# Two gated attention layers, the first restricted to 128 selected keys

A Trainium2 kernel in Tile, and a series of changes to it. Each change is traced through the code, then its result is given.

The kernel walks a list of `units`, each a quarter of a weight tile of 128 columns (80 for `idx`). Slot by slot it loads weights by DMA, splits a later unit into high and low F32R parts, and issues one unit's matmuls on PE. Later steps such as norms, rotary products, softmax and gates are put into `hooks` for following slots. In layer 0 the DVE also works through `fill`, which picks the top 128 keys and writes `mask`; its last call sets `A.open`, and only then may `attend` run for layer 0. PE and SP follow code order throughout, while Activation, DVE and Pool do so only until slot 46; Tile's tags and dependencies order the rest.

## The inputs

The reference program's inputs, by name, type and shape:

~~~text
x: float32 [1, 512, 2048]
a_norm: float32 [1, 2048]
a_w_in: float32 [1, 2048, 6224]
a_q_norm: float32 [1, 128]
a_k_norm: float32 [1, 128]
a_w_out: float32 [1, 2048, 2048]
b_norm: float32 [1, 2048]
b_w_in: float32 [1, 2048, 5120]
b_q_norm: float32 [1, 128]
b_k_norm: float32 [1, 128]
b_w_out: float32 [1, 2048, 2048]
c_norm: float32 [0, 2048]
c_w_in: float32 [0, 2048, 12288]
c_gn: float32 [0, 4096]
c_w_out: float32 [0, 4096, 2048]
d_norm: float32 [0, 2048]
d_w_in: float32 [0, 2048, 8208]
d_f_bias: float32 [0, 16]
d_q_norm: float32 [0, 128]
d_k_norm: float32 [0, 128]
d_w_out: float32 [0, 2048, 2048]
~~~

## The kernel

This version passes the check below.

~~~python
from contextlib import ExitStack
from types import SimpleNamespace
import numpy as np
import concourse.bass as bass
import concourse.tile as tile
from concourse import mybir
from concourse.masks import make_identity
F32 = mybir.dt.float32
F32R = mybir.dt.float32r
BF = mybir.dt.bfloat16
AF = mybir.ActivationFunctionType
OP = mybir.AluOpType
PSUM = bass.MemoryType.PSUM
DRAM = bass.MemoryType.DRAM
P = 128
T = 512
D = 2048
KT = D // P
NQ = T // P
HEADS = 16
GROUP = 4
IDXH = 16
KEEP = 128
EPS = 1e-6
NEG = -1e30
GONE = -3e38
BASE = {1: 0, 0: 2, 2: 3, 3: 6}
QOFF = {qt: b * P for qt, b in BASE.items()}
BANK = {3: (0, 0), 2: (1, 0), 0: (1, 384), 1: (2, 0)}
BLK = 32
class Tile:
    def __init__(self, name, src, X, done, cols=P, t0=0, single=False):
        self.name, self.src, self.X, self.done, self.cols, self.t0 = name, src, X, done, cols, t0
        self.single = single
        self.raw = [None] * 4
        self.cut = [None] * 4
        self.z = None
class Paced:
    def __init__(self, engine, per_column):
        self.engine, self.per_column, self.until = engine, per_column, 0.0
    def __getattr__(self, name):
        f = getattr(self.engine, name)
        def issue(out, *args, **kw):
            n = int(np.prod(out.shape[1:])) if name != "max" else int(np.prod(args[0].shape[1:]))
            self.until += 0.07 + self.per_column * n
            return f(out, *args, **kw)
        return issue
    def slot(self, t):
        self.until = max(self.until, t)
class Layer:
    def __init__(self, L, w, wo, X, qg, kg):
        self.L, self.w, self.wo, self.X, self.qg, self.kg = L, w, wo, X, qg, kg
        self.q, self.sc, self.g, self.B, self.V, self.K = {}, {}, {}, {}, {}, {}
        self.qslot = {}
        self.head = 0
        self.slot = -10
        self.open = True
def build(tc, a):
    nc = tc.nc
    ctx = ExitStack()
    pool = lambda name, bufs=1, **k: ctx.enter_context(tc.tile_pool(name=name, bufs=bufs, **k))
    cp = pool("const")
    ap = pool("acts")
    bp = pool("branch")
    wp = pool("weights")
    kp = pool("work")
    dp = pool("dram", space=DRAM)
    pp = pool("psum", space=PSUM)
    E = mybir.EngineType
    ctx.enter_context(tc.manual_schedule(engines={E.PE, E.SP}))
    opening = ExitStack()
    opening.enter_context(tc.manual_schedule(engines={E.Activation, E.DVE, E.Pool}))
    def t512(tag, name, dt=F32, bufs=None, p=None, cols=T):
        return (p or kp).tile([P, cols], dt, tag=tag, name=name, **({"bufs": bufs} if bufs else {}))
    def tmp(name):
        return t512("t", name, bufs=5)
    def small(tag, name, bufs=2):
        return kp.tile([P, NQ], F32, tag=tag, name=name, bufs=bufs)
    def ps(tag, name, bufs):
        return pp.tile([P, T], F32, tag=tag, name=name, bufs=bufs)
    pss = lambda name: ps("s", name, 3)
    psm = lambda name: ps("sm", name, 1)
    units = []
    hooks = {}
    fill = []
    now = [0]
    SPLIT = 2
    def later(k, f, first=False):
        fs = hooks.setdefault(now[0] + k, [])
        fs.insert(0 if first else len(fs), f)
    def at(slot, f):
        hooks.setdefault(slot, []).append(f)
    OPENING = 46
    SLOT, SPARE, LAG = 2.6, 0.5, 1.0
    dve, gps = Paced(nc.vector, 1.05e-3), Paced(nc.gpsimd, 2.1e-3)
    loads = []
    def plan_loads():
        seen = {}
        for i, (t, q) in enumerate(units):
            key = (t.name, q if t.single else q // 2)
            if key not in seen:
                seen[key] = len(loads)
                loads.append([t, q, 1 if t.single else 2, i])
            loads[seen[key]][3] = i
    RAW = 3
    issued = [0]
    def load(upto, most=99):
        while most and issued[0] < len(loads) and (issued[0] < RAW or loads[issued[0] - RAW][3] <= upto):
            t, q, m, _ = loads[issued[0]]
            raw = wp.tile([P, 4 * m, t.cols], F32, tag="raw", name=f"raw_{t.name}_{q}", bufs=RAW)
            src = t.src.rearrange("p (k n) -> p k n", n=t.cols)
            nc.sync.dma_start(raw, src[:, 4 * q:4 * (q + m)])
            for k in range(m):
                t.raw[q + k] = raw[:, 4 * k:4 * k + 4]
            issued[0] += 1
            most -= 1
    def split(i):
        if i >= len(units):
            return
        t, q = units[i]
        hi = wp.tile([P, 4, t.cols], F32R, tag="whi", name=f"whi_{t.name}_{q}", bufs=3)
        lo = wp.tile([P, 4, t.cols], F32R, tag="wlo", name=f"wlo_{t.name}_{q}", bufs=3)
        r = t.raw[q]
        nc.scalar.copy(hi, r)
        behind = dve.until > (now[0] + LAG) * SLOT and gps.until < now[0] * SLOT + 0.5
        eng = gps if fill or behind else dve
        eng.tensor_tensor(lo, r, hi.bitcast(F32), op=OP.subtract)
        t.cut[q] = (hi, lo)
    def products(i):
        t, q = units[i]
        if q == 0:
            t.z = ps("pj", f"z_{t.name}", 3)
        hi, lo = t.cut[q]
        o = t.z[:t.cols, :T - t.t0]
        for k in range(4):
            kt = 4 * q + k
            xh, xl = (x[:, t.t0:] for x in t.X[kt])
            nc.tensor.matmul(o, lhsT=hi[:, k], rhs=xh, start=kt == 0, stop=False)
            nc.tensor.matmul(o, lhsT=hi[:, k], rhs=xl, start=False, stop=False)
            nc.tensor.matmul(o, lhsT=lo[:, k], rhs=xh, start=False, stop=kt == KT - 1)
        if q == 3:
            t.done(t.z)
    def add(t, quarters=range(4)):
        units.extend((t, q) for q in quarters)
    gains = cp.tile([P, 2 * KT + 4], F32, name="gains")
    ident = cp.tile([P, P], F32, name="ident")
    make_identity(nc, ident)
    ones = cp.tile([P, 1], F32, name="ones")
    dve.memset(ones, 1.0)
    ones_bf = cp.tile([P, 1], BF, name="ones_bf")
    dve.memset(ones_bf, 1.0)
    mhalf = cp.tile([P, NQ], F32, name="mhalf")
    dve.memset(mhalf, -0.5)
    cos = cp.tile([P, T], F32, name="cos")
    sin = cp.tile([P, T], F32, name="sin")
    mask = cp.tile([P, 1280], BF, name="mask")
    def colsum(sq, name):
        t = psm(name)
        for j in range(NQ):
            nc.tensor.matmul(t[:, j:j + 1], lhsT=sq[:, j * P:(j + 1) * P], rhs=ones, start=True, stop=True)
        return t[:, :NQ]
    def bcast(col, name):
        t = psm(name)
        for j in range(NQ):
            nc.tensor.transpose(t[:, j * P:(j + 1) * P], col[:, j:j + 1].to_broadcast([P, P]), ident)
        return t
    def cut_hi(hi, src):
        nc.scalar.copy(hi, src)
    def cut_lo(lo, src, hi):
        dve.tensor_tensor(lo, src, hi.bitcast(F32), op=OP.subtract)
    def layer_stats(Y, ssum):
        L = Y.L
        s = colsum(ssum, f"ss{L}")
        def columns():
            ms = small("ms", f"ms{L}", 1)
            dve.tensor_scalar(ms, s, 1.0 / D, EPS, op0=OP.mult, op1=OP.add)
            Y.rc = small("rc", f"rc{L}", 1)
            gps.tensor_tensor(Y.rc, ms, mhalf, op=OP.pow)
            Y.ce = small("ce", f"ce{L}", 1)
            dve.tensor_scalar(Y.ce, ms, EPS, None, op0=OP.mult)
            Y.cq = small("cq", f"cq{L}", 1)
            dve.tensor_scalar(Y.cq, ms, EPS * P, None, op0=OP.mult)
        def rows():
            b = bcast(Y.rc, f"rb{L}")
            def keep():
                Y.rstd = cp.tile([P, T], F32, tag="rstd", name=f"rstd{L}")
                nc.scalar.copy(Y.rstd, b)
            later(1, keep)
        later(1, columns)
        later(2, rows)
    def rope(z, g, name):
        t1 = tmp(f"t1_{name}")
        t2 = tmp(f"t2_{name}")
        dve.scalar_tensor_tensor(t1, z, g, cos, op0=OP.mult, op1=OP.mult)
        for o, i in ((0, 64), (64, 0)):
            dve.scalar_tensor_tensor(t2[o:o + 64], z[i:i + 64], g[i:i + 64], sin[i:i + 64],
                                           op0=OP.mult, op1=OP.mult)
        (dve if fill else gps).tensor_tensor(t1, t1, t2, op=OP.add)
        return t1
    def square(z, name):
        sq = t512("sq", f"sq_{name}", bufs=1)
        nc.scalar.activation(sq, z, AF.Square)
        return sq
    class Norm:
        def __init__(self, z, name):
            self.name = name
            self.sq = square(z, name)
            self.b = [t512(f"b{i}", f"b{i}_{name}", BF, bufs=1) for i in range(3)]
            nc.scalar.copy(self.b[0], self.sq)
        def middle(self):
            eng = dve if fill else gps
            eng.tensor_tensor(self.sq, self.sq, self.b[0], op=OP.subtract)
            nc.scalar.copy(self.b[1], self.sq)
            eng.tensor_tensor(self.b[2], self.sq, self.b[1], op=OP.subtract)
        def sums(self):
            t = psm(f"cs_{self.name}")
            for j in range(NQ):
                for i in range(3):
                    nc.tensor.matmul(t[:, j:j + 1], lhsT=self.b[i][:, j * P:(j + 1) * P], rhs=ones_bf,
                                     start=i == 0, stop=i == 2)
            return t[:, :NQ]
    def k_tile(Y, g):
        n = f"k{Y.L}_{g}"
        early = Y.L == 0 and g == 1
        v = SimpleNamespace()
        def s1():
            v.n = Norm(v.z, n)
            v.r = rope(v.z, Y.kg, n)
        def s2():
            v.n.middle()
        def s2b():
            v.s = v.n.sums()
        def s3():
            u = small("u", f"u_{n}")
            dve.scalar_tensor_tensor(u, v.s, 1.0 / P, Y.ce, op0=OP.mult, op1=OP.add)
            v.rk = small("rk", f"rk_{n}", 1)
            gps.tensor_tensor(v.rk, u, mhalf, op=OP.pow)
        def s4():
            v.b = bcast(v.rk, f"b_{n}")
        def s5():
            dve.tensor_tensor(v.r, v.r, v.b, op=OP.mult)
            p, th, tl = (bp, "bh15", "bl15") if early else (kp, "kh", "kl")
            kh = t512(th, f"kh_{n}", F32R, p=p)
            kl = t512(tl, f"kl_{n}", F32R, p=p)
            cut_hi(kh, v.r)
            Y.K[g] = (kh, kl)
        def s6():
            cut_lo(Y.K[g][1], v.r, Y.K[g][0])
        def done(z):
            v.z = z
            for k, f in ((1, s1), (2, s2), (3, s2b), (4, s3), (5, s4), (6, s5), (7, s6)):
                later(k, f)
        add(Tile(n, Y.w[16 + g], Y.X, done))
    def v_tile(Y, g):
        n = f"v{Y.L}_{g}"
        early = Y.L == 0 and g == 1
        v = SimpleNamespace()
        def s1():
            v.t = tmp(f"vt_{n}")
            dve.tensor_tensor(v.t, v.z, Y.rstd, op=OP.mult)
        def s2():
            v.p = psm(f"tv_{n}")
            for j in range(NQ):
                nc.tensor.transpose(v.p[:, j * P:(j + 1) * P], v.t[:, j * P:(j + 1) * P], ident)
        def s3():
            p, th, tl = (bp, "bh14", "bl14") if early else (kp, "vh", "vl")
            vh = t512(th, f"vh_{n}", F32R, p=p)
            vl = t512(tl, f"vl_{n}", F32R, p=p)
            cut_hi(vh, v.p)
            cut_lo(vl, v.p, vh)
            Y.V[g] = (vh, vl)
        def done(z):
            v.z = z
            for k, f in ((1, s1), (2, s2), (3, s3)):
                later(k, f)
        add(Tile(n, Y.w[20 + g], Y.X, done))
    def q_tile(Y, h):
        n = f"q{Y.L}_{h}"
        early = Y.L == 0 and h < 8
        v = SimpleNamespace()
        def s1():
            v.n = Norm(v.z, n)
            v.r = rope(v.z, Y.qg, n)
        def s2b():
            v.s = v.n.sums()
        def s2():
            v.n.middle()
            p, th, tl = (bp, f"bh{9 - h % 4}", f"bl{9 - h % 4}") if early else (kp, "qh", "ql")
            qh = t512(th, f"qh_{n}", F32R, p=p)
            ql = t512(tl, f"ql_{n}", F32R, p=p)
            cut_hi(qh, v.r)
            cut_lo(ql, v.r, qh)
            Y.q[h] = (qh, ql)
        def s3():
            u = small("u", f"u_{n}")
            dve.tensor_tensor(u, v.s, Y.cq, op=OP.add)
            sc = small("sc", f"sc_{n}", 6)
            gps.tensor_tensor(sc, u, mhalf, op=OP.pow)
            Y.sc[h] = sc
        def done(z):
            v.z = z
            Y.qslot[h] = now[0]
            for k, f in ((1, s1), (2, s2), (3 + early, s2b), (4 + early, s3)):
                later(k, f)
        add(Tile(n, Y.w[h], Y.X, done))
    def g_tile(Y, h):
        n = f"g{Y.L}_{h}"
        early = Y.L == 0 and h < 8
        v = SimpleNamespace()
        def s1():
            v.gz = tmp(f"gz_{n}")
            dve.tensor_tensor(v.gz, v.z, Y.rstd, op=OP.mult)
            v.th = tmp(f"th_{n}")
            nc.scalar.activation(v.th, v.gz, AF.Tanh, scale=0.5)
        def s2():
            if early:
                u = t512(f"b{'hl'[h % 2]}{11 - h % 4 // 2}", f"gu_{n}", p=bp)
            else:
                u = t512("gu", f"gu_{n}", bufs=2)
            dve.scalar_tensor_tensor(u, v.th, 1.0, v.gz, op0=OP.add, op1=OP.mult)
            Y.g[h] = u
        def done(z):
            v.z = z
            later(1, s1)
            later(2, s2)
        add(Tile(n, Y.w[24 + h], Y.X, done))
    QT = (3, 2, 0, 1)
    def attend(Y, h):
        n = f"{Y.L}_{h}"
        qh, ql = Y.q.pop(h)
        kh, kl = Y.K[h // GROUP]
        v = SimpleNamespace()
        banks = [pss(f"s{i}_{n}") for i in range(3)]
        part = {qt: banks[b][:, c:c + (qt + 1) * P] for qt, (b, c) in BANK.items()}
        for qt in QT:
            w = (qt + 1) * P
            tok = slice(qt * P, qt * P + P)
            nc.tensor.matmul(part[qt], lhsT=qh[:, tok], rhs=kh[:, :w], start=True, stop=False)
            nc.tensor.matmul(part[qt], lhsT=qh[:, tok], rhs=kl[:, :w], start=False, stop=False)
            nc.tensor.matmul(part[qt], lhsT=ql[:, tok], rhs=kh[:, :w], start=False, stop=True)
        def soft():
            v.S = t512("S", f"S{n}", cols=1280)
            v.sm = small("sm", f"sm{n}", 1)
            sc = Y.sc.pop(h)
            mx = small("mx", f"mx{n}", 1)
            nb = small("nb", f"nb{n}", 1)
            for qt in QT:
                off, w, c = QOFF[qt], (qt + 1) * P, slice(qt, qt + 1)
                s = v.S[:, off:off + w]
                dve.tensor_tensor_reduce(s, part[qt], mask[:, off:off + w], op0=OP.add, op1=OP.max,
                                               scale=1.0, scalar=GONE, accum_out=mx[:, c])
                dve.scalar_tensor_tensor(nb[:, c], mx[:, c], -1.0, sc[:, c], op0=OP.mult, op1=OP.mult)
                nc.scalar.activation(s, s, AF.Exp, bias=nb[:, c], scale=sc[:, c], accum_out=v.sm[:, c])
        def norm():
            ri = small("ri", f"ri{n}", 1)
            dve.reciprocal(ri, v.sm)
            for qt in QT:
                r = v.S[:, QOFF[qt]:QOFF[qt] + (qt + 1) * P]
                nc.scalar.activation(r, r, AF.Copy, scale=ri[:, qt:qt + 1])
            v.t = t512("ph", f"pt{n}", cols=1280)
        def turn(lo, hi):
            for m in range(lo, hi):
                i, j = divmod(m, 4)
                src = v.S[BLK * i:BLK * i + BLK].rearrange("p (t j a) -> p j t a", j=4, a=BLK)[:, j]
                dst = v.t[BLK * j:BLK * j + BLK].rearrange("p (i t b) -> p i t b", i=4, b=BLK)[:, i]
                dve.transpose(dst, src)
        def cuts(hi, lo):
            if 0 in hi:
                v.ph = t512("S", f"ph{n}", F32R, cols=1280)
                v.pl = t512("pl", f"pl{n}", F32R, cols=1280)
            for i in hi:
                o = slice(640 * i, 640 * i + 640)
                cut_hi(v.ph[:, o], v.t[:, o])
            for i in lo:
                o = slice(640 * i, 640 * i + 640)
                cut_lo(v.pl[:, o], v.t[:, o], v.ph[:, o])
        def pv():
            vh, vl = Y.V[h // GROUP]
            v.o = ps("o", f"o{n}", 1)
            o = v.o.rearrange("p (q i b) -> p q i b", q=NQ, b=BLK)
            hi, lo = (x.rearrange("p (i t b) -> p t i b", i=4, b=BLK) for x in (v.ph, v.pl))
            runs = ((0, slice(0, 3, 2), slice(BASE[0], BASE[2] + 1, 1)),
                    (0, slice(1, 4, 2), slice(BASE[1], BASE[3] + 1, 6)),
                    (1, slice(1, 4), slice(BASE[1] + 1, BASE[3] + 2, 3)),
                    (2, slice(2, 4), slice(BASE[2] + 2, BASE[3] + 3, 3)),
                    (3, slice(3, 4), slice(BASE[3] + 3, BASE[3] + 4)))
            for c, (l, r) in enumerate(((vh, hi), (vl, hi), (vh, lo))):
                for m, (kt, q, t) in enumerate(runs):
                    nc.tensor.matmul(o[:, q], lhsT=l[:, kt * P:kt * P + P], rhs=r[:, t],
                                     start=m == 0 and c == 0, stop=m == 4 and c == 2)
        def gate():
            v.og = tmp(f"og{n}")
            dve.scalar_tensor_tensor(v.og, v.o, 0.5, Y.g.pop(h), op0=OP.mult, op1=OP.mult)
            bh = t512(f"bh{h}", f"bh{n}", F32R, p=bp)
            cut_hi(bh, v.og)
            bl = t512(f"bl{h}", f"bl{n}", F32R, p=bp)
            Y.B[h] = (bh, bl)
        def rest():
            cut_lo(Y.B[h][1], v.og, Y.B[h][0])
        later(1, soft, True)
        for k, f in ((2, norm), (2, lambda: turn(0, 5)), (3, lambda: turn(5, 11)), (4, lambda: turn(11, 16)),
                     (4, lambda: cuts((0, 1), ())), (5, lambda: cuts((), (0, 1))), (7, pv), (8, gate), (9, rest)):
            later(k, f, k == 5)
    def maybe_attend(Y):
        h = Y.head
        if h < HEADS and Y.open and h in Y.qslot and now[0] >= Y.qslot[h] + 4 and now[0] >= Y.slot + 7:
            Y.head, Y.slot = h + 1, now[0]
            attend(Y, h)
    def mixer_tiles(Y):
        for h in range(HEADS):
            if h % GROUP == 0:
                k_tile(Y, h // GROUP)
                v_tile(Y, h // GROUP)
            q_tile(Y, h)
            g_tile(Y, h)
    def out_tiles(Y, evac):
        ts = []
        for n in range(KT):
            ts.append(Tile(f"o{Y.L}_{n}", Y.wo[n], Y.B, lambda z, n=n: evac(n, z), single=n < 3))
        for t in ts[:3]:
            add(t, range(3))
        for t in ts[:3]:
            add(t, (3,))
        for t in ts[3:]:
            add(t)
    X0, X1 = {}, {}
    A = Layer(0, a["w_a"], a["w_ao"], X0, gains[:, 32:33], gains[:, 33:34])
    B = Layer(1, a["w_b"], a["w_bo"], X1, gains[:, 34:35], gains[:, 35:36])
    A.open = False
    xs = [t512(f"b{'hl'[kt % 2]}{kt // 2}", f"x{kt}", p=bp) for kt in range(KT)]
    def take(X, kt, x, g, L):
        xh = t512(f"xh{kt}", f"xh{L}_{kt}", F32R, p=ap)
        xl = t512(f"xl{kt}", f"xl{L}_{kt}", F32R, p=ap)
        nc.scalar.activation(xh, x, AF.Copy, scale=g)
        dve.scalar_tensor_tensor(xl, x, g, xh.bitcast(F32), op0=OP.mult, op1=OP.subtract)
        X[kt] = (xh, xl)
    ssum = t512("S", "ssum0", cols=1280)[:, :T]
    def x_square(kt):
        if kt == 0:
            nc.scalar.activation(ssum, xs[kt], AF.Square)
        else:
            sq = square(xs[kt], f"x{kt}")
            gps.tensor_tensor(ssum, ssum, sq, op=OP.add)
    cosi = t512("bh15", "cosi", p=bp)
    sini = t512("bl15", "sini", p=bp)
    KH = t512("bh14", "KH", F32R, p=bp)
    KL = t512("bl14", "KL", F32R, p=bp)
    wi = t512("bh13", "wi", p=bp)
    wc = t512("bl8", "wc", p=bp)[:, :NQ * IDXH].rearrange("p (j h) -> p j h", h=IDXH)
    acc = {qt: t512(tag, f"acc{qt}", p=bp) for qt, tag in ((1, "bl13"), (2, "bh12"), (3, "bl12"))}
    NI = T - P
    def key_tile():
        v = SimpleNamespace()
        def s1():
            v.k2 = tmp("ki2")
            for o, i in ((0, 32), (32, 0)):
                nc.scalar.copy(v.k2[o:o + 32], v.z[i:i + 32])
            nc.scalar.copy(wi[:16], v.z[64:80])
            v.kr = tmp("kir")
            dve.tensor_tensor(v.kr[:64], v.z[:64], cosi[:64], op=OP.mult)
            dve.tensor_tensor(v.k2[:64], v.k2[:64], sini[:64], op=OP.mult)
            dve.tensor_tensor(v.kr[:64], v.kr[:64], v.k2[:64], op=OP.add)
        def s2():
            for o in (0, 64):
                nc.scalar.copy(KH[o:o + 64], v.kr[:64])
            v.t = psm("wt")
            for j in range(1, NQ):
                nc.tensor.transpose(v.t[:, 16 * j:16 * j + 16], wi[:16, j * P:(j + 1) * P], ident[:16, :16])
        def s3():
            for o in (0, 64):
                dve.tensor_tensor(KL[o:o + 64], v.kr[:64], KH[:64].bitcast(F32), op=OP.subtract)
            dve.tensor_copy(wc[:, 1:], v.t[:, 16:64].rearrange("p (j h) -> p j h", h=16))
        def done(z):
            v.z = z
            for k, f in ((1, s1), (2, s2), (3, s3)):
                later(k, f)
        return Tile("idx", a["w_idx"], X0, done, cols=80, single=True)
    def index_tile(j):
        v = SimpleNamespace()
        def s1():
            v.sw = tmp(f"sw{j}")
            for o, i in ((0, 32), (32, 0), (64, 96), (96, 64)):
                nc.scalar.copy(v.sw[o:o + 32, :NI], v.z[i:i + 32, :NI])
            v.r = tmp(f"qir{j}")
            dve.tensor_tensor(v.r[:, :NI], v.z[:, :NI], cosi[:, P:], op=OP.mult)
        def s2():
            dve.tensor_tensor(v.sw[:, :NI], v.sw[:, :NI], sini[:, P:], op=OP.mult)
            gps.tensor_tensor(v.r[:, :NI], v.r[:, :NI], v.sw[:, :NI], op=OP.add)
        def s3():
            v.Q = []
            for b in range(2):
                s = slice(64 * b, 64 * b + 64)
                Q = t512(f"b{'hl'[b]}{11 - j % 2}", f"Q{2 * j + b}", F32R, p=bp)
                nc.scalar.copy(Q[s, :NI], v.r[s, :NI])
                v.Q.append(Q)
        def s4():
            for b in range(2):
                s = slice(64 * b, 64 * b + 64)
                o = slice(64 - 64 * b, 128 - 64 * b)
                dve.tensor_tensor(v.Q[b][o, :NI], v.r[s, :NI], v.Q[b][s, :NI].bitcast(F32),
                                        op=OP.subtract)
        def score(b):
            v.b = {}
            for qt in (3, 2, 1):
                w = (qt + 1) * P
                S = v.b[qt] = pss(f"is{2 * j + b}_{qt}")
                lt = v.Q[b][:, (qt - 1) * P:qt * P]
                nc.tensor.matmul(S[:, :w], lhsT=lt, rhs=KH[:, :w], start=True, stop=False)
                nc.tensor.matmul(S[:, :w], lhsT=lt, rhs=KL[:, :w], start=False, stop=True)
        def gather(b):
            h = 2 * j + b
            for qt in (3, 2, 1):
                w = (qt + 1) * P
                rel = tmp(f"rel{h}_{qt}")
                c = wc[:, qt, h:h + 1]
                nc.scalar.activation(rel[:, :w], v.b[qt][:, :w], AF.Relu)
                if h == 0:
                    dve.tensor_scalar(acc[qt][:, :w], rel[:, :w], c, None, op0=OP.mult)
                else:
                    dve.scalar_tensor_tensor(acc[qt][:, :w], rel[:, :w], c, acc[qt][:, :w],
                                                   op0=OP.mult, op1=OP.add)
        def done(z):
            v.z = z
            for k, f in ((1, s1), (2, s2), (3, s3), (4, s4), (6, lambda: score(0)),
                         (7, lambda: (gather(0), score(1))), (8, lambda: gather(1))):
                later(k, f)
            if j == IDXH // 2 - 1:
                later(8, scale)
        return Tile(f"qi{j}", a["w_a"][40 + j], X0, done, t0=P, single=j == 0)
    m8 = {}
    def scale():
        for qt in (1, 2, 3):
            m8[qt] = t512(f"b{'hlh'[qt - 1]}{5 - qt // 3}", f"m8_{qt}", p=bp)[:, :8]
        c = small("u", "rc2")
        dve.tensor_scalar(c, A.rc, 1.0 / 32, None, op0=OP.mult)
        for qt in (3, 2, 1):
            w = (qt + 1) * P
            s = acc[qt][:, :w]
            dve.scalar_tensor_tensor(c[:, qt:qt + 1], A.rc[:, qt:qt + 1], 1.0, c[:, qt:qt + 1],
                                           op0=OP.mult, op1=OP.mult)
            dve.scalar_tensor_tensor(s, s, c[:, qt:qt + 1], A.rstd[:, :w], op0=OP.mult, op1=OP.mult)
            d = acc[qt][:, qt * P:w]
            gps.affine_select(d, d, pattern=[[-1, P]], base=0, channel_multiplier=1,
                                    compare_op=OP.is_ge, fill=NEG)
        for r in range(KEEP // 8):
            for qt in (3, 2, 1):
                fill.append(lambda qt=qt: best(qt))
            for qt in (3, 2, 1):
                fill.append(lambda qt=qt: strike(qt))
        for qt in (3, 2, 1):
            fill.append(lambda qt=qt: to_mask(qt))
    def best(qt):
        dve.max(m8[qt], acc[qt][:, :(qt + 1) * P])
    def strike(qt):
        s = acc[qt][:, :(qt + 1) * P]
        dve.match_replace(s, m8[qt], s, GONE)
    def to_mask(qt):
        w = (qt + 1) * P
        dve.tensor_scalar(mask[:, QOFF[qt]:QOFF[qt] + w], acc[qt][:, :w], GONE / 2, NEG,
                                op0=OP.is_gt, op1=OP.mult)
        if qt == 1:
            A.open = True
    def causal(qt):
        w = (qt + 1) * P
        m = mask[:, QOFF[qt]:QOFF[qt] + w]
        nc.gpsimd.memset(m, 0.0)
        gps.affine_select(m, m, pattern=[[-1, w]], base=qt * P, channel_multiplier=1,
                                compare_op=OP.is_ge, fill=NEG)
    h1 = dp.tile([KT, P, T], F32, name="h1")
    ssum1 = []
    def residual(src, n, L):
        res = tmp(f"res{L}_{n}")
        nc.sync.dma_start(res, src[n])
        return res
    res = {}
    def evac0(n, z):
        def s1():
            r = res.pop((0, n))
            dve.tensor_tensor(r, z, r, op=OP.add)
            nc.sync.dma_start(h1[n], r)
            take(X1, n, r, gains[:, KT + n:KT + n + 1], 1)
            if n == 0:
                ssum1.append(t512("S", "ssum1", cols=1280)[:, :T])
                nc.scalar.activation(ssum1[0], r, AF.Square)
            else:
                sq = square(r, f"h{n}")
                gps.tensor_tensor(ssum1[0], ssum1[0], sq, op=OP.add)
        later(1, s1)
        if n == KT - 1:
            later(4, lambda: layer_stats(B, ssum1[0]))
    def evac1(n, z):
        def s1():
            r = res.pop((1, n))
            w = T // 2 if n == KT - 1 else T
            for c in range(0, T, w):
                dve.tensor_tensor(r[:, c:c + w], z[:, c:c + w], r[:, c:c + w], op=OP.add)
                nc.sync.dma_start(a["out"][n][:, c:c + w], r[:, c:c + w])
        later(1, s1)
    first = (key_tile(), index_tile(0))
    for q in range(4):
        for t in first:
            add(t, (q,))
    for j in range(1, IDXH // 2):
        add(index_tile(j))
    mixer_tiles(A)
    first_out = len(units)
    out_tiles(A, evac0)
    second = len(units)
    mixer_tiles(B)
    second_out = len(units)
    out_tiles(B, evac1)
    for L, start, src in ((0, first_out, a["xT"]), (1, second_out, h1)):
        for i in range(start, start + 4 * KT):
            t, q = units[i]
            if q == 2:
                n = int(t.name.split("_")[1])
                at(i, lambda n=n, L=L, src=src: res.__setitem__((L, n), residual(src, n, L)))
    for qt in (1, 2, 3):
        at(first_out + 20 + qt, lambda qt=qt: causal(qt))
    for kt in range(KT):
        at(9 + 7 * kt // 4, lambda kt=kt: x_square(kt))
    at(38, lambda: layer_stats(A, ssum))
    plan_loads()
    def load_x(q):
        for kt in range(4 * q, 4 * q + 4):
            nc.sync.dma_start(xs[kt], a["xT"][kt])
    def take_x(q):
        for kt in range(4 * q, 4 * q + 4):
            take(X0, kt, xs[kt], gains[:, kt:kt + 1], 0)
    idle = t512("bh9", "idle", BF, p=bp)
    dve.memset(idle, 0.0)
    cold = ps("o", "cold", 1)
    for _ in range(9):
        nc.tensor.matmul(cold, lhsT=idle[:, :P], rhs=idle, start=True, stop=True)
    load(-1, 1)
    nc.sync.dma_start(gains, a["gains"])
    load_x(0)
    load(-1, 2)
    load_x(1)
    causal(0)
    split(0)
    take_x(0)
    split(1)
    for i in range(len(units)):
        now[0] = i
        if i == OPENING:
            opening.close()
        dve.slot(i * SLOT)
        gps.slot(i * SLOT)
        if i in (2, 4):
            take_x(i // 2 + 1)
        split(i + SPLIT)
        if i == 0:
            take_x(1)
        if i in (0, 1):
            load(i + SPLIT, 1)
            load_x(i + 2)
        load(i + SPLIT)
        if i == 1:
            for n, t in (("cosi", cosi), ("sini", sini), ("cos", cos), ("sin", sin)):
                nc.sync.dma_start(t, a[n])
        products(i)
        maybe_attend(A if i < second else B)
        pending = hooks.get(i, [])
        while pending:
            pending.pop(0)()
        while fill and dve.until < (i + 1) * SLOT - SPARE:
            fill.pop(0)()
    for i in sorted(k for k in hooks if k >= len(units)):
        now[0] = i
        maybe_attend(B)
        for f in hooks[i]:
            f()
    ctx.close()
def _rope_tables(d, copies):
    inv = 10000.0 ** (-np.arange(0, d, 2, dtype=np.float32) / np.float32(d))
    ang = np.arange(T, dtype=np.float32)[None, :] * inv.astype(np.float32)[:, None]
    c, s = np.cos(ang).astype(np.float32), np.sin(ang).astype(np.float32)
    cos = np.concatenate([c, c] * copies)
    by_source = np.concatenate([s, -s] * copies)
    by_target = np.concatenate([-s, s] * copies)
    return cos, by_source, by_target
def _tiles(w, width=P):
    k, n = w.shape
    return np.ascontiguousarray(
        w.reshape(k // P, P, n // width, width).transpose(2, 1, 0, 3)).reshape(n // width, P, (k // P) * width)
def kernel(**inputs):
    import concourse.bacc as bacc
    from concourse.bass_utils import run_bass_kernel_spmd
    i = {k: np.asarray(v) for k, v in inputs.items()}
    wa = i["a_w_in"][0]
    cos, sin, _ = _rope_tables(128, 1)
    cosi, _, sini = _rope_tables(64, 2)
    gains = np.concatenate([i["a_norm"][0].reshape(KT, P).T, i["b_norm"][0].reshape(KT, P).T,
                            i["a_q_norm"][0][:, None], i["a_k_norm"][0][:, None],
                            i["b_q_norm"][0][:, None], i["b_k_norm"][0][:, None]], axis=1)
    arrays = {
        "xT": np.ascontiguousarray(i["x"][0].T).reshape(KT, P, T),
        "gains": np.ascontiguousarray(gains),
        "w_a": _tiles(wa[:, :6144]),
        "w_idx": _tiles(wa[:, 6144:], 80)[0],
        "w_ao": _tiles(i["a_w_out"][0]),
        "w_b": _tiles(i["b_w_in"][0]),
        "w_bo": _tiles(i["b_w_out"][0]),
        "cos": cos, "sin": sin, "cosi": cosi, "sini": sini,
    }
    nc = bacc.Bacc("TRN2", target_bir_lowering=False, num_devices=1)
    a = {k: nc.dram_tensor(k, v.shape, mybir.dt.from_np(v.dtype), kind="ExternalInput").ap()
         for k, v in arrays.items()}
    a["out"] = nc.dram_tensor("out", (KT, P, T), F32, kind="ExternalOutput").ap()
    with tile.TileContext(nc) as tc:
        build(tc, a)
    r = run_bass_kernel_spmd(nc, [arrays], core_ids=[0])
    out = np.asarray(r.results[0]["out"])
    return np.ascontiguousarray(out.reshape(D, T).T).reshape(1, T, D)
~~~

## The check

Each version is built for the chip and then run in the instruction-level simulator with its race detector on. The run must end, and the outputs must be finite and agree with the reference within bounds. A version can fail by a data race (a PSUM bank conflict among them), a semaphore race, a deadlock, NaN or inf, wrong values, a read of memory that it has not written, or a refusal by the build. The simulator fills memory that was never written with NaN and refuses most reads of bytes that still belong to an earlier tile. Tile gives a tile its slot at its first write; tiles of one tag take their slots in the order in which the code first writes them, while other ready work may be reordered; a deadlock over slots is found when the kernel is built.

## Change 1, to the kernel above

~~~diff
--- before.py
+++ after.py
@@ -285,7 +285,7 @@
             v.s = v.n.sums()
         def s2():
             v.n.middle()
-            p, th, tl = (bp, f"bh{9 - h % 4}", f"bl{9 - h % 4}") if early else (kp, "qh", "ql")
+            p, th, tl = (bp, f"bh{9 - h}", f"bl{9 - h}") if early else (kp, "qh", "ql")
             qh = t512(th, f"qh_{n}", F32R, p=p)
             ql = t512(tl, f"ql_{n}", F32R, p=p)
             cut_hi(qh, v.r)
@@ -305,8 +305,8 @@
         add(Tile(n, Y.w[h], Y.X, done))
     def g_tile(Y, h):
         n = f"g{Y.L}_{h}"
-        early = Y.L == 0 and h < 8
-        v = SimpleNamespace()
+        early = Y.L == 0 and h < 4
+        v = Layer.__new__(Layer)
         def s1():
             v.gz = tmp(f"gz_{n}")
             dve.tensor_tensor(v.gz, v.z, Y.rstd, op=OP.mult)
~~~

The change gives each early query tile its own pair from `bh9`/`bl9` down to `bh2`/`bl2`, and sends the gates of heads 4 to 7 to the tag `gu`. Two things are to be checked: whether `q_tile` and the outputs `Y.B` take `bh2` to `bh5` in an order without a circular wait, and whether the two `gu` slots free up in time for heads 6 and 7.

`scale` in slot 43 puts 16 * 6 + 3 = 99 calls into `fill`. By the charges of `Paced`, the last sets `A.open` in slot 74. So head h, up to head 8, attends in slot 75 + 7h and its `gate` follows eight slots later. Queries 4 and 5 take `bh5` and `bh4` in slots 89 and 97, before outputs 5 and 4 in slots 118 and 111. With `bh3` the order turns: `gate` of head 3 writes `bh0_3` in slot 104, and query 6 wants the tag in slot 105.

`bh3` has one slot. `bh0_3` is kept for the products of `out_tiles`, which begin at unit 196. On PE, in code order, these stand behind `attend` of head 6 in slot 117, which needs `qh_q0_6`, which needs `bh3`. The circle is closed; `bh2` repeats it with output 2 and query 7.

`gu` holds heads 4 and 5 from slots 93 and 101. DVE is free to run head 4's `gate` before head 6's write. Head 7 needs head 5's `gate`, whose `pv` sits on PE behind the stuck `attend`.

Verdict: it deadlocks.

Result: the version deadlocked.

~~~text
DeadlockException: Deadlock detected!
Tile qh_q0_6_3418 (needed by I-3420, InstTensorCopy from kernel.py::168) is waiting for a slot of tag 'bh3' of pool 'branch' (bufs=1); all of that tag's slots are held by bh0_3_3381.
Tile qh_q0_7_3698 (needed by I-3700, InstTensorCopy from kernel.py::168) is waiting for a slot of tag 'bh2' of pool 'branch' (bufs=1); all of that tag's slots are held by bh0_2_3149.
Tile gu_g0_7_3834 (needed by I-3835, InstTensorScalarPtr from kernel.py::46) is waiting for a slot of tag 'gu' of pool 'work' (bufs=2); all of that tag's slots are held by gu_g0_5_3279, gu_g0_6_3541.
Tile whi_v0_2_1_3873 (needed by I-3875, InstTensorCopy from kernel.py::124) is waiting for a slot of tag 'whi' of pool 'weights' (bufs=3); all of that tag's slots are held by whi_k0_2_2_3760, whi_k0_2_3_3785, whi_v0_2_0_3836.
[cut]
~~~

## Change 2, to the kernel above

~~~diff
--- before.py
+++ after.py
@@ -384,9 +384,10 @@
                     (1, slice(1, 4), slice(BASE[1] + 1, BASE[3] + 2, 3)),
                     (2, slice(2, 4), slice(BASE[2] + 2, BASE[3] + 3, 3)),
                     (3, slice(3, 4), slice(BASE[3] + 3, BASE[3] + 4)))
-            for c, (l, r) in enumerate(((vh, hi), (vl, hi), (vh, lo))):
-                for m, (kt, q, t) in enumerate(runs):
-                    nc.tensor.matmul(o[:, q], lhsT=l[:, kt * P:kt * P + P], rhs=r[:, t],
+            for m, (kt, q, t) in enumerate(runs):
+                key = slice(kt * P, kt * P + P)
+                for c, (l, r) in enumerate(((vh, hi), (vh, lo), (vl, hi))):
+                    nc.tensor.matmul(o[:, q], lhsT=l[:, key], rhs=r[:, t],
                                      start=m == 0 and c == 0, stop=m == 4 and c == 2)
         def gate():
             v.og = tmp(f"og{n}")
~~~

The change swaps the two loops in `pv`, so that each run of columns receives its three products in succession, with the `vh`, `lo` product now second. Two things are to be checked: whether the single `start` matmul leaves every later run's columns of `v.o` to be overwritten first and then accumulated, and whether the reordered pairs still add the same three products over all five `runs`.

`v.o` is one [128, 512] FP32 tile, a single bank. `runs` covers query tiles 0 and 2, then 1 and 3, then 1 to 3, then 2 and 3, then 3. `start` is true for `m == 0 and c == 0` alone, still the first of 15 matmuls. The Trainium skill's PSUM page states that such a matmul clears the written bits of the whole bank on the quadrants it writes, here all four, and that PSUM writes land in issue order. Tiles 0 and 2 are overwritten by it and then added to. Tiles 1 and 3 have clear bits when `m` = 1, `c` = 0 arrives, so that product overwrites and sets them. Every later product finds its bits set.

The tuple holds `(vh, hi)`, `(vh, lo)` and `(vl, hi)`: the same three pairs, the last two exchanged. `key` is the old slice `kt * P:kt * P + P`. Each pair meets each of the five runs once, so query tiles 0 to 3 receive 3, 6, 9 and 12 products. `stop` falls on the last matmul. Only the order of FP32 additions differs.

Verdict: it passes the check.

Result: the version passed the check.

## Change 3, on top of change 2

This one passes the check and is taken as given; later changes start from it.

~~~diff
--- before.py
+++ after.py
@@ -66,10 +66,7 @@
     kp = pool("work")
     dp = pool("dram", space=DRAM)
     pp = pool("psum", space=PSUM)
-    E = mybir.EngineType
-    ctx.enter_context(tc.manual_schedule(engines={E.PE, E.SP}))
-    opening = ExitStack()
-    opening.enter_context(tc.manual_schedule(engines={E.Activation, E.DVE, E.Pool}))
+    ctx.enter_context(tc.manual_schedule())
     def t512(tag, name, dt=F32, bufs=None, p=None, cols=T):
         return (p or kp).tile([P, cols], dt, tag=tag, name=name, **({"bufs": bufs} if bufs else {}))
     def tmp(name):
@@ -85,13 +82,11 @@
     fill = []
     now = [0]
     SPLIT = 2
-    def later(k, f, first=False):
-        fs = hooks.setdefault(now[0] + k, [])
-        fs.insert(0 if first else len(fs), f)
+    def later(k, f):
+        hooks.setdefault(now[0] + k, []).append(f)
     def at(slot, f):
         hooks.setdefault(slot, []).append(f)
-    OPENING = 46
-    SLOT, SPARE, LAG = 2.6, 0.5, 1.0
+    SLOT, SPARE, LAG = 2.6, 0.5, 0.4
     dve, gps = Paced(nc.vector, 1.05e-3), Paced(nc.gpsimd, 2.1e-3)
     loads = []
     def plan_loads():
@@ -222,7 +217,7 @@
     def k_tile(Y, g):
         n = f"k{Y.L}_{g}"
         early = Y.L == 0 and g == 1
-        v = SimpleNamespace()
+        v = Layer.__new__(Layer)
         def s1():
             v.n = Norm(v.z, n)
             v.r = rope(v.z, Y.kg, n)
@@ -254,7 +249,7 @@
     def v_tile(Y, g):
         n = f"v{Y.L}_{g}"
         early = Y.L == 0 and g == 1
-        v = SimpleNamespace()
+        v = Layer.__new__(Layer)
         def s1():
             v.t = tmp(f"vt_{n}")
             dve.tensor_tensor(v.t, v.z, Y.rstd, op=OP.mult)
@@ -277,7 +272,7 @@
     def q_tile(Y, h):
         n = f"q{Y.L}_{h}"
         early = Y.L == 0 and h < 8
-        v = SimpleNamespace()
+        v = Layer.__new__(Layer)
         def s1():
             v.n = Norm(v.z, n)
             v.r = rope(v.z, Y.qg, n)
@@ -306,7 +301,7 @@
     def g_tile(Y, h):
         n = f"g{Y.L}_{h}"
         early = Y.L == 0 and h < 8
-        v = SimpleNamespace()
+        v = Layer.__new__(Layer)
         def s1():
             v.gz = tmp(f"gz_{n}")
             dve.tensor_tensor(v.gz, v.z, Y.rstd, op=OP.mult)
@@ -329,7 +324,7 @@
         n = f"{Y.L}_{h}"
         qh, ql = Y.q.pop(h)
         kh, kl = Y.K[h // GROUP]
-        v = SimpleNamespace()
+        v = Layer.__new__(Layer)
         banks = [pss(f"s{i}_{n}") for i in range(3)]
         part = {qt: banks[b][:, c:c + (qt + 1) * P] for qt, (b, c) in BANK.items()}
         for qt in QT:
@@ -364,16 +359,12 @@
                 src = v.S[BLK * i:BLK * i + BLK].rearrange("p (t j a) -> p j t a", j=4, a=BLK)[:, j]
                 dst = v.t[BLK * j:BLK * j + BLK].rearrange("p (i t b) -> p i t b", i=4, b=BLK)[:, i]
                 dve.transpose(dst, src)
-        def cuts(hi, lo):
-            if 0 in hi:
-                v.ph = t512("S", f"ph{n}", F32R, cols=1280)
-                v.pl = t512("pl", f"pl{n}", F32R, cols=1280)
-            for i in hi:
-                o = slice(640 * i, 640 * i + 640)
-                cut_hi(v.ph[:, o], v.t[:, o])
-            for i in lo:
-                o = slice(640 * i, 640 * i + 640)
-                cut_lo(v.pl[:, o], v.t[:, o], v.ph[:, o])
+        def cut():
+            v.ph = t512("S", f"ph{n}", F32R, cols=1280)
+            cut_hi(v.ph, v.t)
+        def cut2():
+            v.pl = t512("pl", f"pl{n}", F32R, cols=1280)
+            cut_lo(v.pl, v.t, v.ph)
         def pv():
             vh, vl = Y.V[h // GROUP]
             v.o = ps("o", f"o{n}", 1)
@@ -398,10 +389,9 @@
             Y.B[h] = (bh, bl)
         def rest():
             cut_lo(Y.B[h][1], v.og, Y.B[h][0])
-        later(1, soft, True)
-        for k, f in ((2, norm), (2, lambda: turn(0, 5)), (3, lambda: turn(5, 11)), (4, lambda: turn(11, 16)),
-                     (4, lambda: cuts((0, 1), ())), (5, lambda: cuts((), (0, 1))), (7, pv), (8, gate), (9, rest)):
-            later(k, f, k == 5)
+        for k, f in ((1, soft), (2, norm), (2, lambda: turn(0, 5)), (3, lambda: turn(5, 10)),
+                     (4, lambda: turn(10, 16)), (5, cut), (6, cut2), (7, pv), (8, gate), (9, rest)):
+            later(k, f)
     def maybe_attend(Y):
         h = Y.head
         if h < HEADS and Y.open and h in Y.qslot and now[0] >= Y.qslot[h] + 4 and now[0] >= Y.slot + 7:
@@ -451,7 +441,7 @@
     acc = {qt: t512(tag, f"acc{qt}", p=bp) for qt, tag in ((1, "bl13"), (2, "bh12"), (3, "bl12"))}
     NI = T - P
     def key_tile():
-        v = SimpleNamespace()
+        v = Layer.__new__(Layer)
         def s1():
             v.k2 = tmp("ki2")
             for o, i in ((0, 32), (32, 0)):
@@ -477,7 +467,7 @@
                 later(k, f)
         return Tile("idx", a["w_idx"], X0, done, cols=80, single=True)
     def index_tile(j):
-        v = SimpleNamespace()
+        v = Layer.__new__(Layer)
         def s1():
             v.sw = tmp(f"sw{j}")
             for o, i in ((0, 32), (32, 0), (64, 96), (96, 64)):
@@ -644,8 +634,6 @@
     split(1)
     for i in range(len(units)):
         now[0] = i
-        if i == OPENING:
-            opening.close()
         dve.slot(i * SLOT)
         gps.slot(i * SLOT)
         if i in (2, 4):
~~~

## Change 4, on top of change 3

~~~diff
--- before.py
+++ after.py
@@ -1,5 +1,4 @@
 from contextlib import ExitStack
-from types import SimpleNamespace
 import numpy as np
 import concourse.bass as bass
 import concourse.tile as tile
@@ -300,7 +299,7 @@
         add(Tile(n, Y.w[h], Y.X, done))
     def g_tile(Y, h):
         n = f"g{Y.L}_{h}"
-        early = Y.L == 0 and h < 8
+        early = Y.L == 0 and h < 4
         v = Layer.__new__(Layer)
         def s1():
             v.gz = tmp(f"gz_{n}")
@@ -309,7 +308,7 @@
             nc.scalar.activation(v.th, v.gz, AF.Tanh, scale=0.5)
         def s2():
             if early:
-                u = t512(f"b{'hl'[h % 2]}{11 - h % 4 // 2}", f"gu_{n}", p=bp)
+                u = t512(f"b{'hl'[h % 2]}{11 - h // 2}", f"gu_{n}", p=bp)
             else:
                 u = t512("gu", f"gu_{n}", bufs=2)
             dve.scalar_tensor_tensor(u, v.th, 1.0, v.gz, op0=OP.add, op1=OP.mult)
~~~

The change sends the gates of layer 0's heads 4 to 7 to the tag `gu`, keeps heads 0 to 3 on `bh11` to `bl10`, and removes the `SimpleNamespace` import. Two things are to be checked: whether `gate` for heads 4 and 5 precedes, in program order, the `gu` writes of heads 6 and 7, and whether no use of `SimpleNamespace` remains.

`scale` fills `fill` with 99 calls in slot 43. By the charges of `Paced`, the last one sets `A.open` in slot 74, so head h, up to head 8, attends in slot 75 + 7h and its `gate` comes eight slots later: slot 111 for head 4, slot 118 for head 5. The gate tiles of heads 4 to 7 end in units 91, 99, 107 and 115, and `s2` writes `gu` two slots after each: 93, 101, 109 and 117. Both later writes precede the `gate` that would free their slot, 109 before 111 and 117 before 118.

`gu` has two slots, held by `gu_g0_4` and `gu_g0_5`. In the version it starts from, `manual_schedule()` names no engines, so DVE keeps code order too. In slot 109 DVE waits to write `gu_g0_6`. The slot it needs is released by head 4's `gate`, a DVE instruction of slot 111 standing behind that write. The circle is closed, and the build deadlocks.

No use of `SimpleNamespace` remains: all seven namespaces are already `Layer.__new__(Layer)`, so removing the import is harmless.

Verdict: it deadlocks.

Result: the version deadlocked.

~~~text
DeadlockException: Deadlock detected!
Tile gu_g0_6_3528 (needed by I-3529, InstTensorScalarPtr from kernel.py::45) is waiting for a slot of tag 'gu' of pool 'work' (bufs=2); all of that tag's slots are held by gu_g0_4_3004, gu_g0_5_3266.
Tile raw_k0_2_2_3581 (needed by I-3582, InstDMACopy from kernel.py::106) is waiting for a slot of tag 'raw' of pool 'weights' (bufs=3); all of that tag's slots are held by raw_g0_7_0_3389, raw_g0_7_2_3448, raw_k0_2_0_3512.
If the tiles on a line above must be live at the same time, raise bufs= for their tag or give some of them another tag.
  line 699, in kernel: with tile.TileContext(nc) as tc:
~~~

## Change 5, on top of change 3

~~~diff
--- before.py
+++ after.py
@@ -1,5 +1,4 @@
 from contextlib import ExitStack
-from types import SimpleNamespace
 import numpy as np
 import concourse.bass as bass
 import concourse.tile as tile
@@ -375,10 +374,9 @@
                     (1, slice(1, 4), slice(BASE[1] + 1, BASE[3] + 2, 3)),
                     (2, slice(2, 4), slice(BASE[2] + 2, BASE[3] + 3, 3)),
                     (3, slice(3, 4), slice(BASE[3] + 3, BASE[3] + 4)))
-            for m, (kt, q, t) in enumerate(runs):
-                key = slice(kt * P, kt * P + P)
-                for c, (l, r) in enumerate(((vh, hi), (vh, lo), (vl, hi))):
-                    nc.tensor.matmul(o[:, q], lhsT=l[:, key], rhs=r[:, t],
+            for c, (l, r) in enumerate(((vh, hi), (vl, hi), (vh, lo))):
+                for m, (kt, q, t) in enumerate(runs):
+                    nc.tensor.matmul(o[:, q], lhsT=l[:, kt * P:kt * P + P], rhs=r[:, t],
                                      start=m == 0 and c == 0, stop=m == 4 and c == 2)
         def gate():
             v.og = tmp(f"og{n}")
~~~

The change makes the product pair the outer loop and the column run the inner loop in `pv`, and removes the `SimpleNamespace` import. Two things are to be checked: whether the one `start` matmul leaves each column of `v.o` to be overwritten by its first product and accumulated by the rest, and whether every former use of `SimpleNamespace` is already replaced.

With `c` outside, the first five matmuls are the `(vh, hi)` products of the five `runs`, and `start` is true only for the first. The Trainium skill's PSUM page states that it clears the written bits of the whole bank on the quadrants written; `v.o` is exactly one bank and each product writes 128 partitions. So query tiles 0 and 2 are overwritten by `m` = 0, and tiles 1 and 3, their bits clear, by `m` = 1. Runs 2 to 4 touch only tiles 1 to 3, whose bits are set by then, and add. The ten products of `c` = 1 and 2 add as well, and `stop` falls on the fifteenth. Tag `o` has its own bank, so no other group clears these bits. `lo` is ready: `cut2` runs one slot before `pv`.

The version it starts from has `Layer.__new__(Layer)` in `k_tile`, `v_tile`, `q_tile`, `g_tile`, `attend`, `key_tile` and `index_tile`, all seven former uses. `Layer` declares no `__slots__`, so the bare objects take attributes such as `v.z`. The removed import is named nowhere.

Verdict: it passes the check.

Result: the version passed the check.

## Change 6, on top of change 3

~~~diff
--- before.py
+++ after.py
@@ -1,5 +1,4 @@
 from contextlib import ExitStack
-from types import SimpleNamespace
 import numpy as np
 import concourse.bass as bass
 import concourse.tile as tile
@@ -309,7 +308,7 @@
             nc.scalar.activation(v.th, v.gz, AF.Tanh, scale=0.5)
         def s2():
             if early:
-                u = t512(f"b{'hl'[h % 2]}{11 - h % 4 // 2}", f"gu_{n}", p=bp)
+                u = t512(f"b{'hl'[h % 2]}{11 - h // 2}", f"gu_{n}", p=bp)
             else:
                 u = t512("gu", f"gu_{n}", bufs=2)
             dve.scalar_tensor_tensor(u, v.th, 1.0, v.gz, op0=OP.add, op1=OP.mult)
~~~

The change moves the gates of layer 0's heads 4 to 7 from `bh11` to `bl10` onto `bh9`, `bl9`, `bh8` and `bl8`, and removes the `SimpleNamespace` import. Two things are to be checked: whether `attend` reads the queries of heads 4 and 5 before these gates' first writes in program order, and whether `gate` reads these gates before `Y.B[8]` and `Y.B[9]` take those tags.

Query 4 takes `bh9` and `bl9` in slot 89. The gate of head 4 ends in unit 91, and `s2` now writes it to `bh9` in slot 93; head 5's gate wants `bl9` in slot 101. By the charges of `Paced`, the 99 calls of `fill` end in slot 74, so `attend` of head 4 comes in slot 75 + 28 = 103. Both gate writes precede the read that frees their tags. For `bh8`, gate 6 in slot 109 also precedes head 5's `attend` in slot 110.

`bh9` has one slot, and `manual_schedule()` keeps DVE in code order. DVE stops in slot 93 at `gu_g0_4` until head 4's scores have read `qh_q0_4`. Those scores need three `s` banks, of which there are three, and head 3 takes them in slot 96. Only head 3's `soft`, DVE work of slot 97, frees them, and it stands behind the stopped write. The circle is closed.

The second order does hold: `gate` of heads 4 to 7 reads in slots 111 to 132, and `Y.B[8]` and `Y.B[9]` follow in 139 and 147. It is never reached.

Verdict: it deadlocks.

Result: the version deadlocked.

~~~text
DeadlockException: Deadlock detected!
Tile gu_g0_4_3004 (needed by I-3005, InstTensorScalarPtr from kernel.py::45) is waiting for a slot of tag 'bh9' of pool 'branch' (bufs=1); all of that tag's slots are held by qh_q0_4_2865.
Tile raw_q0_6_2_3028 (needed by I-3029, InstDMACopy from kernel.py::106) is waiting for a slot of tag 'raw' of pool 'weights' (bufs=3); all of that tag's slots are held by raw_g0_5_0_2817, raw_g0_5_2_2910, raw_q0_6_0_2984.
If the tiles on a line above must be live at the same time, raise bufs= for their tag or give some of them another tag.
  line 699, in kernel: with tile.TileContext(nc) as tc:
~~~
